# Winograd-form seven-product scheme for the second column half of the last down-projection group, with combined-weight tiles and reworked weight order

A Trainium2 kernel in Tile, reviewed for correctness before it was run.

## The reference

~~~python
import jax, jax.numpy as jnp
from jax import lax
import numpy as np
D_MODEL = 1024
BATCH = 1
SEQ = 1024
DEPTH = 1
DEC_BATCH = 8
DEC_SEQ = 8
PAST_LEN = 8192
PAGE_SIZE = 128
MIX_W = D_MODEL
GROUP_W = MIX_W // 2
N_HEADS_A = 8
N_HEADS_B = 8
HEAD_DIM = GROUP_W // N_HEADS_A
K_A = 3
K_B = 31
IN_COLS = 5 * GROUP_W
D_FF = ((8 * D_MODEL // 3 + 255) // 256) * 256
EPS = 1e-6
kernel_name = "hybrid_shortconv_conformer_decode_step"
def rmsnorm(x, g):
    xf = x.astype(jnp.float32)
    r = xf * lax.rsqrt(jnp.mean(xf * xf, axis=-1, keepdims=True) + EPS)
    return (r * g.astype(jnp.float32)).astype(x.dtype)
def layernorm(x, g, b):
    xf = x.astype(jnp.float32)
    mu = jnp.mean(xf, axis=-1, keepdims=True)
    xc = xf - mu
    var = jnp.mean(xc * xc, axis=-1, keepdims=True)
    r = xc * lax.rsqrt(var + EPS) * g.astype(jnp.float32) + b.astype(jnp.float32)
    return r.astype(x.dtype)
def causal_dwconv(u, hist, w):
    k, c = w.shape
    up = jnp.concatenate([hist.astype(u.dtype), u], axis=1)
    y = lax.conv_general_dilated(up, w.astype(u.dtype)[:, None, :], window_strides=(1,),
                                 padding='VALID', dimension_numbers=('NWC', 'WIO', 'NWC'),
                                 feature_group_count=c)
    return y, up[:, up.shape[1] - (k - 1):]
def layer(x, hist_a, hist_b, g_mix, w_in, conv_a_w, conv_b_w, conv_b_bias, ln_b_g, ln_b_b,
          w_out, g_ffn, w_gate, w_up, w_down):
    h = rmsnorm(x, g_mix)
    z = jnp.einsum('btd,dc->btc', h, w_in)
    b_gate, c_gate, v, glu_val, glu_gate = jnp.split(z, 5, axis=-1)
    conv_a, new_a = causal_dwconv(c_gate * v, hist_a, conv_a_w)
    y_a = b_gate * conv_a
    u_b = glu_val * jax.nn.sigmoid(glu_gate)
    conv_b, new_b = causal_dwconv(u_b, hist_b, conv_b_w)
    y_b = jax.nn.silu(layernorm(conv_b + conv_b_bias.astype(conv_b.dtype), ln_b_g, ln_b_b))
    x = x + jnp.einsum('btc,cd->btd', jnp.concatenate([y_a, y_b], axis=-1), w_out)
    h2 = rmsnorm(x, g_ffn)
    f = jax.nn.silu(jnp.einsum('btd,df->btf', h2, w_gate)) * jnp.einsum('btd,df->btf', h2, w_up)
    x = x + jnp.einsum('btf,fd->btd', f, w_down)
    return x, new_a, new_b
def setup_inputs(seed: int = 0) -> dict:
    key = jax.random.key(seed)
    ks = jax.random.split(key, 20)
    f32 = jnp.float32
    nrm = lambda k, s, sc: (jax.random.normal(k, s, f32) * sc).astype(f32)
    return {
        "x_prompt": nrm(ks[0], (BATCH, SEQ, D_MODEL), 1.0),
        "x_sample": nrm(ks[1], (DEC_BATCH, DEC_SEQ, D_MODEL), 1.0),
        "state_conv_a": nrm(ks[2], (DEPTH, DEC_BATCH, K_A - 1, GROUP_W), 1.0),
        "state_conv_b": nrm(ks[3], (DEPTH, DEC_BATCH, K_B - 1, GROUP_W), 1.0),
        "g_mix": 1.0 + nrm(ks[4], (DEPTH, D_MODEL), 0.1),
        "w_in": nrm(ks[5], (DEPTH, D_MODEL, IN_COLS), D_MODEL ** -0.5),
        "conv_a_w": nrm(ks[6], (DEPTH, K_A, GROUP_W), K_A ** -0.5),
        "conv_b_w": nrm(ks[7], (DEPTH, K_B, GROUP_W), K_B ** -0.5),
        "conv_b_bias": nrm(ks[8], (DEPTH, GROUP_W), 0.02),
        "ln_b_g": 1.0 + nrm(ks[9], (DEPTH, GROUP_W), 0.1),
        "ln_b_b": nrm(ks[10], (DEPTH, GROUP_W), 0.02),
        "w_out": nrm(ks[11], (DEPTH, MIX_W, D_MODEL), MIX_W ** -0.5),
        "g_ffn": 1.0 + nrm(ks[12], (DEPTH, D_MODEL), 0.1),
        "w_gate": nrm(ks[13], (DEPTH, D_MODEL, D_FF), D_MODEL ** -0.5),
        "w_up": nrm(ks[14], (DEPTH, D_MODEL, D_FF), D_MODEL ** -0.5),
        "w_down": nrm(ks[15], (DEPTH, D_FF, D_MODEL), D_FF ** -0.5),
        "g_final": 1.0 + nrm(ks[16], (D_MODEL,), 0.1),
    }
def reference(x_prompt, x_sample, state_conv_a, state_conv_b, g_mix, w_in, conv_a_w, conv_b_w,
              conv_b_bias, ln_b_g, ln_b_b, w_out, g_ffn, w_gate, w_up, w_down, g_final):
    xp, xs = x_prompt, x_sample
    bp = x_prompt.shape[0]
    pa, pb, sa, sb = [], [], [], []
    for l in range(DEPTH):
        params = (g_mix[l], w_in[l], conv_a_w[l], conv_b_w[l], conv_b_bias[l], ln_b_g[l], ln_b_b[l],
                  w_out[l], g_ffn[l], w_gate[l], w_up[l], w_down[l])
        za = jnp.zeros((bp, K_A - 1, GROUP_W), xp.dtype)
        zb = jnp.zeros((bp, K_B - 1, GROUP_W), xp.dtype)
        xp, npa, npb = layer(xp, za, zb, *params)
        xs, nsa, nsb = layer(xs, state_conv_a[l], state_conv_b[l], *params)
        pa.append(npa); pb.append(npb); sa.append(nsa); sb.append(nsb)
    y_prompt = rmsnorm(xp, g_final)
    y_sample = rmsnorm(xs, g_final)
    new_conv_a_prompt = jnp.stack(pa, axis=0)
    new_conv_b_prompt = jnp.stack(pb, axis=0)
    new_conv_a_sample = jnp.stack(sa, axis=0)
    new_conv_b_sample = jnp.stack(sb, axis=0)
    return (y_prompt, y_sample, new_conv_a_prompt, new_conv_b_prompt, new_conv_a_sample, new_conv_b_sample)
_drawn_inputs = setup_inputs
def setup_inputs(seed=0):
    import zlib
    import numpy as np
    out = dict(_drawn_inputs(seed))
    spreads = {}
    factors = {'conv_b_bias': 4.107, 'ln_b_b': 7.375}
    for name, (base, spread) in spreads.items():
        noise = np.random.default_rng([zlib.crc32(name.encode()), seed]).standard_normal(out[name].shape)
        drawn = base * np.exp(spread * noise) if base else spread * noise
        out[name] = __import__('jax').numpy.asarray(drawn.astype(out[name].dtype))
    for name, factor in factors.items():
        out[name] = (out[name] * factor).astype(out[name].dtype)
    return out
~~~

## The kernel before

This version passed the check below.

Parts that the change does not touch are left out, as marked.

~~~python
from contextlib import ExitStack
import concourse.bass as bass
import concourse.tile as tile
from concourse import mybir
from concourse._compat import with_exitstack
F16 = mybir.dt.float16
F32 = mybir.dt.float32
AF = mybir.ActivationFunctionType
ALU = mybir.AluOpType
P = 128
D = 1024
KB = D // P
GW = 512
NJ = GW // P
DFF = 2816
NF = DFF // P
KA = 3
KBW = 31
TP = 1024
SB = 8
ST = 8
TS = SB * ST
T = TP + TS
HA = KA - 1
HB = KBW - 1
EPS = 1e-6
HT = T // 2
CW = 272
NC = T // CW
WSC = 128.0
ASC = 4.0
PG1, PG2, PG3 = 0, 8, 16
PCA = 24
PCB = PCA + NJ * KA
PBI = PCB + NJ * KBW
PLG = PBI + NJ
PLB = PLG + NJ
NPAR = PLB + NJ
ORDER = [b for j in range(NJ) for b in (16 + j, 12 + j)] + [
    b for j in range(NJ) for b in (4 + j, 8 + j, j)
]
GROUPS = [(0, 6), (6, 12), (12, 18), (18, 22)]
NST = HA + HB + SB * HA + SB * HB
FIRST = [(0, 128), (128, 144)] + [(c * CW, CW) for c in range(1, NC)]
NEARLY, NWIDE = 3, 1
LAST = [(0, 272), (272, 272)]
LAST_PE, LAST_POOL = (1, 2), (2, 5)
SUMS_AT = {HT: 0.6, CW: 0.8}
PAIR = [(0, 0), (0, 1), (1, 0), (1, 1)]
TRIPLE = [(0, 0), (0, 1), (1, 0), (1, 1), (2, 0), (2, 1)]
NE = 2
WS = 512
NSLOT = 8
AHEAD = 12
NHALF = 18
STARTUP = """
SQ00 SQ01 HV00 WH0 HV01 HV02 ST00 WL0 RY0 RM0 SQ11 N00 N01 SQ10 N02 T06 WH1 HP10 T00 T04 T02
HI06 T03 HI00 T01 HP11 HI02 T05 HI04 HI03 WL1 HI01 ST10 WH2 ST11 T07 LP00 LO03 LO02 RM1 LO04 RY1
HI05 LO01 N10 HI07 LO06 SQ21 N11 LO05 N12 M00h0 WL2 SQ20 T12 LP07 M01h0 WH3 HV20 M02h0 HI12
M01h1 T10 LP12 T15 HI10 HP21 T13 M00h1 HI15 T11 SQ30 T17 M02h1 WL3 HI13 M03h0 ST20 HI11 SQ31 T16
# ... lines 61 to 71 left out
NACT, OTHERS = 2, 0.4
PART1, PART2, PART3 = (0.8, 0.95), (0.9, 0.9), 0.95
NPART, NBEG = 3, 3
ORDER1 = (*range(NPART, KB), *range(NPART))
LASTG = len(GROUPS) - 1
SEVEN = [
    ("A11", "B11", "X"),
    ("S2", "T2", "Y"),
    ("S1", "T1", "Z"),
    ("S3", "T3", "Y"),
    ("A12", "B21", "X"),
    ("S4", "B22", "Z"),
    ("A22", "T4", "Y"),
]
SEVEN_DOWN = [SEVEN[i] for i in (1, 0, 2, 3, 4, 5, 6)]
# ... lines 87 to 91 left out
def trunk(ctx, tc, x, par, sta, stb, w_in, w_o, w_gu, w_ds, w_dl, y, st_out):
    nc = tc.nc
    pe, act, dve, gps = nc.tensor, nc.scalar, nc.vector, nc.gpsimd
    cst = ctx.enter_context(tc.tile_pool(name="cst", bufs=1))
    upool = ctx.enter_context(tc.tile_pool(name="upool", bufs=18))
    wp = ctx.enter_context(tc.tile_pool(name="wp", bufs=2))
    sm = ctx.enter_context(tc.tile_pool(name="sm", bufs=11))
    early = ExitStack()
    ctx.callback(early.close)
    vpool = early.enter_context(tc.tile_pool(name="vpool", bufs=9))
# ... lines 102 to 109 left out
    def unit(shape, dt=F32):
        return upool.tile(shape, dt, tag="u", name=nm("u"))
    def unit_v(shape, dt=F32):
        return vpool.tile(shape, dt, tag="v", name=nm("v"))
    def small():
        return sm.tile([P, HT], F32, tag="s", name=nm("s"))
    psum = {}
    def cut_banks(part, key, name):
        part.close()
        psum[key] = part.enter_context(
            tc.tile_pool(name=name, bufs=1, space=bass.MemoryType.PSUM)
# ... lines 121 to 124 left out
    def bank():
        k = "aabbaa"[psum["n"] % 6]
        psum["n"] += 1
        return psum[k].tile([P, 512], F32, tag="one", name=nm("one"), bufs=4 if k == "a" else 2)
    def bank2():
        k = psum["turns"][psum["n"] % len(psum["turns"])]
        psum["n"] += 1
        return psum[k].tile(
            [P, 2, 512], F32, tag="two", name=nm("two"), bufs=psum["turns"].count(k)
        )
    def conv_banks():
        return psum["b"].tile([P, TP], F32, tag="cv", name=nm("cv"), bufs=2)
    def stat_banks():
        if psum["phase"] == "rest":
            return bank2()
        if psum["phase"] == "tail":
            return psum["b"].tile([P, 1, 512], F32, tag="stat", name=nm("stat"), bufs=2)
        if psum["phase"] == "first":
            return psum["b"].tile([P, 1, 512], F32, tag="stat", name=nm("stat"), bufs=2)
        return psum["b"].tile([P, 2, 512], F32, tag="stat", name=nm("stat"))
    def prm(i):
        return par_t[:, i : i + 1]
    def load_w(src, n, resident=False):
        if resident:
            wf = unit([P, 1024])
        else:
            wf = wp.tile([P, 4 * WS], F32, tag="wf", name=nm("wf"))
# ... lines 152 to 155 left out
    def split_w(wf, resident=False, on_pool=False):
# ... lines 157 to 159 left out
        else:
            whl = wp.tile([P, 2, WS], F16, tag="whl", name=nm("whl"), bufs=NSLOT)
# ... lines 162 to 169 left out
    midway = []
    def products(outs, terms, first=True, last=True, part=(0, None), low_last=False):
        todo = [(i, q) for i in range(len(terms)) for q in range(3)]
        if low_last:
# ... lines 174 to 176 left out
        for n, (i, q) in enumerate(todo):
# ... lines 178 to 183 left out
            for out, (hl, t0) in zip(outs, acts):
# ... lines 185 to 191 left out
                )
    def pair_products(acc, terms, **kw):
        products([acc[:, i, :CW] for i in range(2)], terms, **kw)
    def high(hi, tmp):
        act.activation(hi, tmp, AF.Copy)
    def low(lo, tmp, hi, eng=dve):
        eng.tensor_tensor(lo, tmp, hi, ALU.subtract)
    def column_sums(parts):
        st = stat_banks()
        if len(parts[0].shape) == 3:
# ... lines 202 to 212 left out
    def like(ap, t):
        return t[:, : ap.shape[1]] if len(ap.shape) == 2 else halves(t[:, : 2 * ap.shape[2]])
    def rstd_steps(sums, inv_n, scale, tiles=None):
        m, y0, t1, r = tiles or (like(sums, small()) for _ in range(4))
        act.activation(y0, sums, AF.Abs_reciprocal_sqrt, bias=epst[:, 0:1], scale=inv_n)
# ... lines 218 to 223 left out
        return newton
    def rstd_kept(sums, inv_n, scale, copied=False):
        y0 = like(sums, small())
        t = like(sums, small()) if copied else sums
# ... lines 228 to 238 left out
        return newton
    def add_with(eps, o, sq):
        if eps:
            dve.scalar_tensor_tensor(o, o, eps, sq, ALU.add, ALU.add)
        else:
            dve.tensor_tensor(o, o, sq, ALU.add)
    xt = cst.tile([P, KB, T], F32, name="xt")
    par_t = cst.tile([P, NPAR], F32, name="par_t")
    ones = cst.tile([P, P], F32, name="ones")
    epst = cst.tile([P, 1], F32, name="epst")
    three_halves = cst.tile([P, 1], F32, name="three_halves")
    dum = cst.tile([P, 1], F32, name="dum")
    sacc = cst.tile([P, NJ, SB, ST], F32, name="sacc")
# ... lines 252 to 254 left out
    act.activation(dum[:, 0:1], epst[:, 0:1], AF.Abs_reciprocal_sqrt)
    def load_x(t0, cw):
        nc.sync.dma_start(
            xt[:, :, t0 : t0 + cw], x[:, :, t0 : t0 + cw].rearrange("k p t -> p k t")
        )
    def first_load(i):
        return load_w(w_in[i // 2, :, (i % 2) * 1024 : (i % 2 + 1) * 1024], 1024, resident=True)
    gps.dma_start(par_t, par)
    w4f = []
    for what, i in (
        ("x", 0), ("w", 0), ("x", 1), ("w", 1), ("w", 2), ("x", 2), ("w", 3), ("x", 3), ("x", 4)
    ):
        if what == "x":
            load_x(*FIRST[i])
        else:
# ... lines 270 to 275 left out
    def run(steps):
        for _ in steps:
            pass
    raws = [(w_in[i], 2048, True) for i in range(2, 10)]
    entries = [dict(raw=r, off=WS * q, n=WS) for r in range(8) for q in range(4)]
    W_IN = 0
    W_O = {}
    for s, b in [(0, b) for b in range(KB)] + [(1, b) for b in ORDER1]:
        if b >= NPART and s:
            W_O[s, b] = W_O[0, b]
            continue
        if b % 2 == 0 or s and b == NPART:
            raws.append((w_o[b // 2], 2048, s == 0 and b < 2 * (NPART // 2 + 1)))
        r, o, e = len(raws) - 1, (b % 2) * 1024, len(entries)
        if b < NPART:
            W_O[s, b] = [(e + q, 0) for q in range(2)]
            entries += [dict(raw=r, off=o + WS * q, n=WS) for q in range(2)]
        else:
            W_O[s, b] = [(e, q * WS) for q in range(2)]
            entries.append(dict(raw=r, off=o, n=1024, resident=True))
    W_GU, W_DN = {}, {}
    def gate_up_entries(n):
        W_GU[n] = len(entries)
        if n < NE:
            entries.extend(dict(raw=len(raws), off=WS * q, n=WS) for q in range(4))
        else:
            entries.extend(dict(raw=len(raws), strassen=a[0], n=WS) for a in SEVEN)
        raws.append((w_gu[n], 2048, False))
    for n in range(GROUPS[0][1]):
        gate_up_entries(n)
    for g, (n0, n1) in enumerate(GROUPS):
        if g < LASTG:
            gate_up_entries(n1)
            wd = (n1 - n0) * P // 2
            for p in range(KB // 2):
                W_DN[g, p] = len(entries)
                entries += [dict(raw=len(raws), strassen=a[0], n=wd) for a in SEVEN_DOWN]
                raws.append((w_ds[g, p], 4 * wd, False))
            for n in range(n1 + 1, GROUPS[g + 1][1]):
                gate_up_entries(n)
        else:
            for b in range(KB):
                W_DN[g, b] = len(entries)
                entries.append(dict(raw=len(raws), off=WS * (b % 4), n=WS))
                if b % 4 == 3:
                    raws.append((w_dl[b // 4], 2048, False))
    scaled, loaded, sums = set(), {}, {}
    whl = {}
    late = []
    def prepare(i):
        e = entries[i]
        r = e["raw"]
        for q in (r, r + 1) if r > 1 else (r,):
            if q < len(raws) and q not in loaded:
                loaded[q] = load_w(*raws[q][:2])
        raw = loaded[r]
        later = i > 0 and entries[i - 1]["raw"] == r
        for q in (r, r + 1) if later else (r,):
            if q < len(raws) and raws[q][2] and q not in scaled:
                scaled.add(q)
                scale_w(loaded[q][:, : raws[q][1]])
        name = e.get("strassen")
        if name is None:
            o, n = e["off"], e["n"]
            return split_w(raw[:, o : o + n], e.get("resident") and unit_v, raws[r][2])
        n = e["n"]
        a11, a12, a21, a22 = (raw[:, n * q : n * (q + 1)] for q in range(4))
        if name == "S2":
            s1, s2 = (small()[:, :n] for _ in range(2))
            gps.tensor_tensor(s1, a21, a22, ALU.add)
            gps.tensor_tensor(s2, s1, a11, ALU.subtract)
            sums["S1"], sums["S2"] = s1, s2
            src = s2
        elif name == "S1":
            src = sums["S1"]
        elif name == "S3":
            gps.tensor_tensor(a21, a11, a21, ALU.subtract)
            src = a21
        elif name == "S4":
            src = sums["S2"]
            gps.tensor_tensor(src, a12, src, ALU.subtract)
        else:
            src = {"A11": a11, "A12": a12, "A22": a22}[name]
        return split_w(src)
    tasks = []
    marks = {}
    def add(ws, emit, post, *bg):
        tasks.append((ws, emit, post, bg))
    def flush():
        now = list(late)
        late.clear()
        for fn in now:
            more = fn()
            if more:
                late.append(more)
    live, at = set(), {}
    def fill_one(t, first=None):
        i = len(at)
        if i == len(entries) or first is not None and first[i] > t + AHEAD:
            return False
        res = entries[i].get("resident", False)
        if res and t < marks["out"] or not res and len(live) == NSLOT:
            return False
        whl[i], fn = prepare(i)
        at[i] = t
        late.append(fn)
        if not res:
            live.add(i)
        return True
    def fill(t, n):
        while len(at) < n:
            fill_one(t)
        flush()
    def run_tasks():
        first, last = {}, {}
        for t, (ws, *_) in enumerate(tasks):
            for w in ws:
                first.setdefault(w, t)
                last[w] = t
        for t, (ws, emit, post, bg) in enumerate(tasks):
            flush()
            for _ in range(2):
                if not fill_one(t, first):
                    break
            while any(w not in whl for w in ws):
                assert fill_one(t, first)
            if any(at[w] == t for w in ws):
                flush()
            out = emit()
            fn = post(out)
            if fn:
                late.append(fn)
            for b in bg:
                b()
            live.difference_update({w for w in live if last[w] == t})
        while late:
            flush()
    class Stream:
        def __init__(self, steps):
            self.steps, self.owed = steps, 0.0
        def __call__(self, n):
            self.owed += n
            while self.owed >= 1:
                self.owed -= 1
                if next(self.steps, self) is self:
                    self.owed = 0.0
                    return
    IN_SC = 1.0 / (WSC * ASC)
    up = []
    cb = []
    ssteps = []
    def pieces(acc, flat, pr, sa, t0):
        out = []
        for i in range(acc.shape[1]):
# ... lines 430 to 432 left out
            if n < CW:
                v = lambda z: z[:, n:CW].rearrange("p (b t) -> p b t", b=SB)
                out.append((sa, v(a), v(f)))
        if acc.shape[1] == 2 and t0 + 2 * CW <= TP:
            o = pr[:, t0 : t0 + 2 * CW]
            return [(halves(o), acc[:, :, :CW], flat)]
        return out
    def value_evac(j, acc, sg, t0):
        for o, a, f in pieces(acc, sg, up[j][:, HB:], us[j // 2][:, j % 2, :, HB:], t0):
            dve.scalar_tensor_tensor(o, a, IN_SC, f, ALU.mult, ALU.mult)
    def new_u():
        u = unit([P, HB + TP])
        gps.memset(u[:, :HB], 0.0)
        up.append(u)
    def prompt_taps():
        for j0 in range(0, NJ, 2):
            order = [(k, j) for k in range(NACT, KBW) for j in (j0, j0 + 1)]
            cv = [conv_banks() for _ in range(2)]
            for k, j in order:
# ... lines 452 to 460 left out
                if k == KBW - 1:
                    while j not in first_taps:
                        others(1)
                    gps.tensor_tensor(o_, o_, first_taps.pop(j), ALU.add)
                yield
    def act_taps():
        for j in range(NJ):
            while j not in u_full:
                yield
            for k in range(NACT):
# ... lines 471 to 553 left out
    def first_rstd(s, which):
# ... lines 555 to 569 left out
        else:
            dve.scalar_tensor_tensor(st, t1, 1.5 * ASC, y0, ALU.add, ALU.mult)
    def first_norm(s, k, part):
        hk = h[k][:, :, chunk(s)]
        if part == "T":
# ... lines 575 to 580 left out
        else:
            low(hk[:, 1], of_k.pop((s, k)), hk[:, 0], gps if part == "LP" else dve)
    def first_task(s, i, part):
        t0, cw = FIRST[s]
        c, o = t0 // CW, t0 % CW
# ... lines 586 to 642 left out
    def in_task(i, hf):
        ws = [W_IN + 2 * i, W_IN + 2 * i + 1]
        t0 = hf * HT
        def emit():
            acc = bank2()
            pair_products(
# ... lines 649 to 664 left out
    for j in range(2, NJ):
        for q, hf in PAIR:
            def post(acc, j=j, q=q, hf=hf):
                if q == 0:
                    if hf == 0:
# ... lines 670 to 735 left out
    def layer_norm():
# ... lines 737 to 746 left out
        for s in range(2):
# ... lines 748 to 752 left out
            got = []
            def first(tot=tot, s=s, c=c, got=got):
                if s == 0:
                    begin("out", "aab")
# ... lines 757 to 787 left out
    ln = Stream(layer_norm())
    def out_task(b, s, *bg, part=None):
        ws = W_O[s, b]
        def terms(ks):
            out = []
            for k in ks:
# ... lines 794 to 800 left out
        def emit_b():
# ... lines 802 to 807 left out
            return acc
        def emit():
            acc = bank2()
            pair_products(acc, terms(range(KB)))
            return acc
        def post(acc):
            o = quarter(xt[:, b], s)
            dve.scalar_tensor_tensor(o, acc[:, :, :CW], IN_SC, o, ALU.mult, ALU.add)
# ... lines 816 to 825 left out
    def add_square(key, b, s):
# ... lines 827 to 833 left out
        eps = EPS * D / P if len(others) == 1 else None
        return lambda: add_with(eps, o, sq)
    def operand(name, kp):
        return ops[name][kp // 2], (kp % 2) * HT
    pend = []
    def put(name, u, s, t):
        hl = [quarter(ops[name][u][:, i], s) for i in range(2)]
        high(hl[0], t)
        pend.append((hl[1], t, hl[0]))
    def settle(n):
        while len(pend) > n:
            low(*pend.pop(0))
    tqs = {}
    def second_norm(s):
# ... lines 848 to 850 left out
        midway.append((PART3, sums))
        while not got:
            yield
        r = got[0]()
        for name in ("B11", "B12", "B21", "B22"):
            if name not in ops:
                ops[name] = [unit([P, 2, T], F16) for _ in range(2)]
        for u in range(2):
            for q in range(2):
                tq = tqs[s, u, q] = (unit if (s, u, q) == (0, 0, 0) else unit_v)([P, 2, 2, CW])
                for kk in range(2):
                    k = 4 * q + 2 * u + kk
                    dve.scalar_tensor_tensor(
                        tq[:, kk], quarter(xt[:, k], s), prm(PG2 + k), r, ALU.mult, ALU.mult
                    )
                for hf in range(2):
# ... lines 867 to 871 left out
    def combinations(s):
        for name in ("T1", "T2", "T3", "T4"):
            if name not in ops:
                ops[name] = [unit([P, 2, T], F16) for _ in range(2)]
        for u in range(2):
            (b11, b12), (b21, b22) = ([tqs[s, u, q][:, :, hf] for hf in range(2)] for q in range(2))
            t = {}
            for name, a, b in (
                ("T3", b22, b12), ("T1", b12, b11), ("T2", b22, "T1"), ("T4", b21, "T2")
            ):
                t[name] = halves(small())
                dve.tensor_tensor(t[name], a, t.get(b, b) if isinstance(b, str) else b, ALU.subtract)
                put(name, u, s, t[name])
                settle(1)
                yield
        settle(0)
        yield
    halfp = {}
    def half(shape, dt=F32):
        return halfp["pool"].tile(shape, dt, tag="h", name=nm("h"))
    fop, fl, kept = {}, {}, {}
    fu = {}
    def f_done(n, hf, c):
        g = next(i for i, (_, n1) in enumerate(GROUPS) if n < n1)
        i, odd = divmod(n - GROUPS[g][0], 2)
        if g == LASTG:
            hl = fl[n, hf] = half([P, 2, HT], F16)
            high(hl[:, 0], c)
            return lambda: low(hl[:, 1], c, hl[:, 0]) and None
        o = fop.setdefault((g, i), {})
        def new(name):
            if i:
                o[name] = half([P, 2, HT], F16)
            else:
                pair = {"T1": "T2", "T2": "T1", "T3": "T4", "T4": "T3", "B21": "B22", "B22": "B21"}
                if name == "B11" or g == 0 and name in ("T3", "T4"):
                    o[name] = half([P, 2, HT], F16)
                elif ("pair", name) in o:
                    o[name] = o["pair", name]
                else:
                    two = unit([P, 2, 2, HT], F16)
                    o[name], o["pair", pair[name]] = two[:, 0], two[:, 1]
            return o[name]
        def put_f(name, t):
            hl = new(name)
            high(hl[:, 0], t)
            return lambda: low(hl[:, 1], t, hl[:, 0])
        if not odd:
            if hf == 1:
                kept["B12", g, i] = c
                return None
            b12 = kept["B12", g, i]
            t1 = kept["T1", g, i] = small()
            dve.tensor_tensor(t1, b12, c, ALU.subtract)
            todo = [put_f("B11", c), put_f("T1", t1)]
            def go():
                for fn in todo:
                    fn()
            return go
        if hf == 1:
            t3, t2 = kept["B12", g, i], kept["T1", g, i]
            fn1 = put_f("B22", c)
            dve.tensor_tensor(t3, c, t3, ALU.subtract)
            dve.tensor_tensor(t2, c, t2, ALU.subtract)
            fn2 = put_f("T3", t3)
            fn3 = put_f("T2", t2)
            def go():
                fn1()
                fn2()
                return lambda: fn3() and None
            return go
        t2 = kept["T1", g, i]
        fn1 = put_f("B21", c)
        def go():
            fn1()
            dve.tensor_tensor(c, c, t2, ALU.subtract)
            fn2 = put_f("T4", c)
            return lambda: fn2() and None
        return go
    def plain_task(n, q, s, *bg):
        ws = [W_GU[n] + 2 * q, W_GU[n] + 2 * q + 1]
        def emit():
            acc = bank2()
            terms = []
            for k in range(KB):
                acts = [operand(f"B{k // 4 + 1}{hf + 1}", k % 4) for hf in range(2)]
                terms.append(
                    (whl[ws[k // 4]], (k % 4) * P, [(hl, c0 + s * CW) for hl, c0 in acts])
                )
            pair_products(acc, terms)
            return acc
        def post(acc):
            if q == 0:
                if n not in fu:
# ... lines 966 to 974 left out
    def begin_strassen():
        begin("rest", "aabb")
        early.close()
        halfp["pool"] = ctx.enter_context(tc.tile_pool(name="halfp", bufs=NHALF))
        for n in range(NE):
            for hf in (1, 0):
                def start(n=n, hf=hf):
                    return f_done(n, hf, fu[n][:, hf * HT : (hf + 1) * HT])
                def delayed(k, fn):
                    return fn() if k == 0 else (lambda: delayed(k - 1, fn))
                late.append(lambda k=3 * (2 * n + 1 - hf), fn=start: delayed(k, fn))
    def strassen_tasks(n):
        bk = {}
        def gated(c, hf, sg):
            def go():
                dve.scalar_tensor_tensor(c, c, ASC, sg, ALU.mult, ALU.mult)
                return f_done(n, hf, c.rearrange("p h w -> p (h w)"))
# ... lines 992 to 996 left out
        def task(p):
            w = W_GU[n] + p
            _, b_, a_ = SEVEN[p]
            fresh = p < 3
            def emit():
                if psum["phase"] != "rest":
                    begin_strassen()
# ... lines 1004 to 1010 left out
            def post(_):
                X, Y, Z = (bk[a][:, :, :CW] if a in bk else None for a in "XYZ")
# ... lines 1013 to 1038 left out
    for b in range(NPART):
        out_task(b, 0, lambda: ln(1) if 0 not in ln_done else None, part="a")
    for b in range(KB):
        def bg(b=b):
            if b >= NPART:
                ln(1 if b < KB - 1 else 100)
            if b == KB - 1:
                sn[0](1)
        out_task(b, 0, bg, part="b" if b < NPART else None)
    for i, b in enumerate(ORDER1):
        def bg(i=i):
            if i < 5:
                sn[0](1)
            else:
                sn[0](100)
                comb[0](2)
            if i == KB - 1:
                sn[1](1)
        out_task(b, 1, bg)
    for s in range(2):
        for n in range(NE):
            for q in range(2):
                def bg(i=2 * n + q, s=s):
                    if s == 0:
                        comb[0](2 if i < 3 else 100)
                        sn[1]((1, 1, 2, 100)[i])
                    else:
                        comb[1](2.5 if i < 3 else 100)
                plain_task(n, q, s, bg)
    def down_strassen(g, p):
        bk = {}
        m = (GROUPS[g][1] - GROUPS[g][0]) // 2
        def task(q):
            w = W_DN[g, p] + q
            _, b_, a_ = SEVEN_DOWN[q]
            fresh = q < 3
            def emit():
                if fresh:
                    bk[a_] = bank2()
                terms = []
                for i in range(m):
                    hl = fop[g, i][b_]
                    terms.append((whl[w], i * P, [(hl, 0), (hl, CW)]))
                pair_products(bk[a_], terms, first=fresh, last=q >= 4)
            def to_x(r, hf):
                o = halves(xt[:, 2 * p + r, hf * HT : (hf + 1) * HT])
                dve.scalar_tensor_tensor(o, bk[a_][:, :, :CW], IN_SC, o, ALU.mult, ALU.add)
            def post(_):
                for r, hf in (
                    ((0, 1),),
                    ((0, 1), (1, 0), (1, 1)),
                    ((1, 1),),
                    ((1, 1),),
                    ((0, 0),),
                    ((0, 1),),
                    ((1, 0),),
                )[q]:
                    to_x(r, hf)
            add([w], emit, post)
        for q in range(7):
            task(q)
    def last_products(acc, b, t0, cw, ks=None, **kw):
        n0, n1 = GROUPS[LASTG]
        w = whl[W_DN[LASTG, b]]
        n = min(cw, CW)
        outs = [acc[:, i, :n] for i in range(cw // n)]
        hf, o = divmod(t0, HT)
        terms = [
            (w, (k - n0) * P, [(fl[k, hf], o + i * n) for i in range(cw // n)])
            for k in ks or range(n0, n1)
        ]
        products(outs, terms, **kw)
    def shaped(ap):
        return halves(ap) if ap.shape[1] == HT else ap
    def last_post(b, t0, cw):
        def post(acc):
            cols = slice(t0, t0 + cw)
            o = shaped(xt[:, b, cols])
            a = acc[:, :, :CW] if cw == HT else acc[:, 0, :cw]
            dve.scalar_tensor_tensor(o, a, IN_SC, o, ALU.mult, ALU.add)
            hf = t0 // HT
            wide = cw == HT
            if wide and hf not in squares:
                squares[hf] = keep_sq = small()
                act.activation(keep_sq, xt[:, b, cols], AF.Square)
                return None
            sq = small()[:, :cw]
            act.activation(sq, xt[:, b, cols], AF.Square)
            n_pe = LAST_PE[t0 == LAST[-1][0]]
            if b >= KB - n_pe:
                parts.setdefault(t0, []).append(sq)
                return None
            c = squares[hf][:, t0 - hf * HT : t0 - hf * HT + cw]
            if wide or b < KB - n_pe - 1:
                return lambda: gps.tensor_tensor(c, c, sq, ALU.add) and None
            return lambda: add_with(EPS * D / P, c, sq)
        return post
    def last_task(b, t0, cw, *bg):
        def emit():
            if (b, t0) == (NWIDE + 1, LAST[0][0]):
                begin("tail", "aabb")
            if psum["phase"] == "rest" or psum["n"] % 4 < 2:
                acc = bank2()
            else:
                acc = psum["b"].tile([P, 1, 512], F32, tag="one", name=nm("one"), bufs=2)
                psum["n"] += 1
            last_products(acc, b, t0, cw)
            return acc
        add([W_DN[LASTG, b]], emit, last_post(b, t0, cw), *bg)
    squares, parts = {}, {}
    def final_norm(t0, cw, fast):
        hf = t0 // HT
        cols = slice(t0, t0 + cw)
        got = []
        def sums():
            c = squares[hf][:, t0 - hf * HT : t0 - hf * HT + cw]
            st = column_sums([shaped(p) for p in [c] + parts.pop(t0, [])])
            got.append(rstd_steps(st, 1.0 / D, 1.0) if cw == HT else rstd_kept(st, 1.0 / D, 1.0, fast))
        if fast:
            sums()
        else:
            if cw < HT:
                yield
            midway.append((SUMS_AT[cw], sums))
            while not got:
                yield
        if fast:
            for k in LAST_POOL:
                act.activation(xt[:, k, cols], xt[:, k, cols], AF.Copy, scale=prm(PG3 + k))
        r = got[0]()
        if fast:
            r, rs = r
        for k in range(KB):
            o = shaped(xt[:, k, cols])
            if fast and k in LAST_POOL:
                gps.tensor_tensor(o, o, rs, ALU.mult)
            else:
                dve.scalar_tensor_tensor(o, o, prm(PG3 + k), r, ALU.mult, ALU.mult)
            n = 2 if fast else 4
            if k % n == n - 1:
                nc.sync.dma_start(
                    y[k + 1 - n : k + 1, :, cols].rearrange("k p t -> p k t"),
                    xt[:, k + 1 - n : k + 1, cols],
                )
            if k % 2 == 1 or not fast:
                yield
    def last_group():
        n0, n1 = GROUPS[LASTG]
        def part_task(b, part):
            def emit():
                if part == "a":
                    keep["last", b] = bank2()
                acc = keep["last", b]
                ks = range(n0, n1 - 1) if part == "a" else [n1 - 1]
                last_products(acc, b, HT, HT, ks, first=part == "a", last=part == "b")
                return acc
            add([W_DN[LASTG, b]], emit, last_post(b, HT, HT) if part == "b" else lambda _: None)
        for part in "ab":
            for b in range(NEARLY):
                part_task(b, part)
        for b in range(NEARLY, KB):
            last_task(b, HT, HT)
        norms = [Stream(final_norm(HT, HT, False))]
        for b in range(NWIDE):
            last_task(b, 0, HT, lambda: norms[0](1))
        for t0, cw in LAST:
            for b in range(NWIDE, KB):
                def bg(b=b, t0=t0, cw=cw):
                    for st in norms:
                        st(1)
                    if b == KB - 1:
                        norms.append(Stream(final_norm(t0, cw, t0 == LAST[-1][0])))
                        if t0 == LAST[-1][0]:
                            for st in norms:
                                st(100)
                last_task(b, t0, cw, bg)
    for n in range(NE, GROUPS[0][1]):
        strassen_tasks(n)
    for g, (n0, n1) in enumerate(GROUPS[:-1]):
        strassen_tasks(n1)
        for p in range(KB // 2):
            down_strassen(g, p)
        for n in range(n1 + 1, GROUPS[g + 1][1]):
            strassen_tasks(n)
    last_group()
    run_tasks()
def kernel(**inputs):
    import numpy as np
    import concourse.bacc as bacc
    from concourse.bass_utils import run_bass_kernel_spmd
    a = {k: np.asarray(v) for k, v in inputs.items()}
    def cols(v):
        return np.asarray(v).reshape(-1, P).T
    def tiles(w):
        k, m = w.shape
        return w.reshape(k // P, P, m // P, P).transpose(2, 1, 0, 3).reshape(m // P, P, k)
    def joined(t, j):
        n, p, m = t.shape
        return t.reshape(n // j, j, p, m).transpose(0, 2, 1, 3).reshape(n // j, p, j * m)
    def quads(w):
        t = tiles(w).reshape(KB // 2, 2, P, -1, 2, P).transpose(0, 2, 1, 4, 3, 5)
        return t.reshape(KB // 2, P, -1)
    xs = np.concatenate([a["x_prompt"].reshape(TP, D), a["x_sample"].reshape(TS, D)], 0)
    par = np.concatenate(
        [cols(a["g_mix"]), cols(a["g_ffn"]), cols(a["g_final"])]
        + [a["conv_a_w"][0].reshape(KA, NJ, P).transpose(2, 1, 0).reshape(P, -1)]
        + [a["conv_b_w"][0].reshape(KBW, NJ, P).transpose(2, 0, 1).reshape(P, -1)]
        + [cols(a["conv_b_bias"]), cols(a["ln_b_g"]), cols(a["ln_b_b"])],
        1,
    )
    def hist(s, n):
        s = s[0].reshape(SB, n, NJ, P).transpose(3, 2, 0, 1)
        z = np.zeros((P, NJ, SB, n + ST), s.dtype)
        z[:, :, :, :n] = s
        return z
    arrays = {
        "x": xs.T.reshape(KB, P, T),
        "par": par,
        "sta": hist(a["state_conv_a"], HA),
        "stb": hist(a["state_conv_b"], HB),
        "w_in": joined(tiles(a["w_in"][0])[ORDER], 2),
        "w_o": joined(tiles(a["w_out"][0]), 2),
        "w_gu": np.concatenate([tiles(a["w_gate"][0]), tiles(a["w_up"][0])], 2),
        "w_ds": np.stack([quads(a["w_down"][0][n0 * P : n1 * P]) for n0, n1 in GROUPS[:-1]]),
        "w_dl": joined(tiles(a["w_down"][0][GROUPS[-1][0] * P :]), 4),
    }
    arrays = {k: np.ascontiguousarray(v) for k, v in arrays.items()}
    nc = bacc.Bacc("TRN2", target_bir_lowering=False, num_devices=1)
    aps = {
        k: nc.dram_tensor(k, v.shape, mybir.dt.from_np(v.dtype), kind="ExternalInput").ap()
        for k, v in arrays.items()
    }
    y = nc.dram_tensor("y", (KB, P, T), F32, kind="ExternalOutput").ap()
    st = nc.dram_tensor("st", (P, NJ, NST), F32, kind="ExternalOutput").ap()
    with tile.TileContext(nc) as tc:
        trunk(tc, **aps, y=y, st_out=st)
    r = run_bass_kernel_spmd(nc, [arrays], core_ids=[0]).results[0]
    out = np.asarray(r["y"]).reshape(D, T).T
    s = np.asarray(r["st"]).transpose(2, 1, 0).reshape(NST, GW)
    e = [HA, HA + HB, HA + HB + SB * HA]
    c = np.ascontiguousarray
    return (
        c(out[:TP]).reshape(1, TP, D),
        c(out[TP:]).reshape(SB, ST, D),
        c(s[: e[0]]).reshape(1, 1, HA, GW),
        c(s[e[0] : e[1]]).reshape(1, 1, HB, GW),
        c(s[e[1] : e[2]]).reshape(1, SB, HA, GW),
        c(s[e[2] :]).reshape(1, SB, HB, GW),
    )
~~~

## The change

The last group's down projection on columns `HT..T` used plain products. It now uses the seven-product scheme of the other groups, splitting those columns into two `CW` blocks and pairing even and odd f blocks. Weight combinations S1/S2 and S3/S4 are built on the Pool engine and kept in spare `half` slots, while the plain `D` tiles stay resident for the first column half. Four pairs of output blocks run in staged tasks, so the early stages cover the latency of the last f block and the squares for the final norm start early.

~~~diff
--- before.py
+++ after.py
@@ -41,9 +41,10 @@
 ]
 GROUPS = [(0, 6), (6, 12), (12, 18), (18, 22)]
 NST = HA + HB + SB * HA + SB * HB
 FIRST = [(0, 128), (128, 144)] + [(c * CW, CW) for c in range(1, NC)]
-NEARLY, NWIDE = 3, 1
+NWIDE = 1
+NSUMS = 5
 LAST = [(0, 272), (272, 272)]
 LAST_PE, LAST_POOL = (1, 2), (2, 5)
 SUMS_AT = {HT: 0.6, CW: 0.8}
 PAIR = [(0, 0), (0, 1), (1, 0), (1, 1)]
@@ -313,13 +314,19 @@
                 raws.append((w_ds[g, p], 4 * wd, False))
             for n in range(n1 + 1, GROUPS[g + 1][1]):
                 gate_up_entries(n)
         else:
-            for b in range(KB):
-                W_DN[g, b] = len(entries)
-                entries.append(dict(raw=len(raws), off=WS * (b % 4), n=WS))
-                if b % 4 == 3:
-                    raws.append((w_dl[b // 4], 2048, False))
+            for what in "D0 S0 D2 S1 D4 S2 U0 D1 U1 D3 D6 S3 U2 D5 U3 D7".split():
+                d = int(what[1])
+                p = d // 2 if what[0] == "D" else d
+                W_DN[g, what] = len(entries)
+                e = dict(raw=len(raws) + p // 2, off=2 * WS * (p % 2), n=WS)
+                if what[0] == "D":
+                    e["off"] += WS * (d % 2)
+                else:
+                    e.update(strassen=what[0], resident="half")
+                entries.append(e)
+            raws += [(w_dl[i], 2048, False) for i in range(2)]
     scaled, loaded, sums = set(), {}, {}
     whl = {}
     late = []
     def prepare(i):
@@ -338,8 +345,21 @@
         if name is None:
             o, n = e["off"], e["n"]
             return split_w(raw[:, o : o + n], e.get("resident") and unit_v, raws[r][2])
         n = e["n"]
+        if name in "SU":
+            m = n // 2
+            a11, a12, a21, a22 = (raw[:, e["off"] + m * q :][:, :m] for q in range(4))
+            both = small()[:, :n]
+            one, two = both[:, :m], both[:, m:]
+            if name == "S":
+                gps.tensor_tensor(one, a21, a22, ALU.add)
+                gps.tensor_tensor(two, one, a11, ALU.subtract)
+            else:
+                gps.tensor_tensor(one, a11, a21, ALU.subtract)
+                gps.tensor_tensor(two, a12, a22, ALU.subtract)
+                gps.tensor_tensor(two, two, one, ALU.add)
+            return split_w(both, half)
         a11, a12, a21, a22 = (raw[:, n * q : n * (q + 1)] for q in range(4))
         if name == "S2":
             s1, s2 = (small()[:, :n] for _ in range(2))
             gps.tensor_tensor(s1, a21, a22, ALU.add)
@@ -367,21 +387,26 @@
         for fn in now:
             more = fn()
             if more:
                 late.append(more)
-    live, at = set(), {}
+    live, live_sums, at = set(), set(), {}
     def fill_one(t, first=None):
         i = len(at)
         if i == len(entries) or first is not None and first[i] > t + AHEAD:
             return False
         res = entries[i].get("resident", False)
-        if res and t < marks["out"] or not res and len(live) == NSLOT:
+        if res == "half":
+            if len(live_sums) == NSUMS:
+                return False
+        elif res and t < marks["out"] or not res and len(live) == NSLOT:
             return False
         whl[i], fn = prepare(i)
         at[i] = t
         late.append(fn)
         if not res:
             live.add(i)
+        elif res == "half":
+            live_sums.add(i)
         return True
     def fill(t, n):
         while len(at) < n:
             fill_one(t)
@@ -406,9 +431,10 @@
             if fn:
                 late.append(fn)
             for b in bg:
                 b()
-            live.difference_update({w for w in live if last[w] == t})
+            for held in (live, live_sums):
+                held.difference_update({w for w in held if last[w] == t})
         while late:
             flush()
     class Stream:
         def __init__(self, steps):
@@ -890,15 +916,45 @@
     def half(shape, dt=F32):
         return halfp["pool"].tile(shape, dt, tag="h", name=nm("h"))
     fop, fl, kept = {}, {}, {}
     fu = {}
+    def last_operands(i, odd, c, hl):
+        low(hl[:, 1], c, hl[:, 0])
+        c1, c2 = c[:, :CW], c[:, CW:HT]
+        def put_t(k, name, t):
+            o = fop[LASTG, i, name] = tops[i, k // 2][:, :, (k % 2) * CW :][:, :, :CW]
+            high(o[:, 0], t)
+            return lambda: low(o[:, 1], t, o[:, 0])
+        if not odd:
+            for k in range(2):
+                tops[i, k] = half([P, 2, HT], F16)
+            t1 = small()[:, :CW]
+            dve.tensor_tensor(t1, c2, c1, ALU.subtract)
+            kept["T1", LASTG, i], kept["B12", LASTG, i] = t1, c2
+            fn = put_t(0, "T1", t1)
+            return lambda: fn() and None
+        t2, t3 = kept["T1", LASTG, i], kept["B12", LASTG, i]
+        dve.tensor_tensor(t2, c2, t2, ALU.subtract)
+        fn2 = put_t(1, "T2", t2)
+        dve.tensor_tensor(t3, c2, t3, ALU.subtract)
+        fn3 = put_t(2, "T3", t3)
+        dve.tensor_tensor(c1, c1, t2, ALU.subtract)
+        fn4 = put_t(3, "T4", c1)
+        def go():
+            fn2()
+            fn3()
+            fn4()
+        return go
+    tops = {}
     def f_done(n, hf, c):
         g = next(i for i, (_, n1) in enumerate(GROUPS) if n < n1)
         i, odd = divmod(n - GROUPS[g][0], 2)
         if g == LASTG:
             hl = fl[n, hf] = half([P, 2, HT], F16)
             high(hl[:, 0], c)
-            return lambda: low(hl[:, 1], c, hl[:, 0]) and None
+            if hf == 0:
+                return lambda: low(hl[:, 1], c, hl[:, 0]) and None
+            return lambda: last_operands(i, odd, c, hl)
         o = fop.setdefault((g, i), {})
         def new(name):
             if i:
                 o[name] = half([P, 2, HT], F16)
@@ -1096,44 +1152,107 @@
                     to_x(r, hf)
             add([w], emit, post)
         for q in range(7):
             task(q)
-    def last_products(acc, b, t0, cw, ks=None, **kw):
+    def last_products(acc, b, t0, cw):
         n0, n1 = GROUPS[LASTG]
-        w = whl[W_DN[LASTG, b]]
+        w = whl[W_DN[LASTG, f"D{b}"]]
         n = min(cw, CW)
         outs = [acc[:, i, :n] for i in range(cw // n)]
         hf, o = divmod(t0, HT)
         terms = [
-            (w, (k - n0) * P, [(fl[k, hf], o + i * n) for i in range(cw // n)])
-            for k in ks or range(n0, n1)
+            (w, ((k - n0) // 2 + (k - n0) % 2 * 2) * P, [(fl[k, hf], o + i * n) for i in range(cw // n)])
+            for k in range(n0, n1)
         ]
-        products(outs, terms, **kw)
+        products(outs, terms)
+    def last_seventh(out, p, w_, b_, **kw):
+        what, col = {
+            "A11": (f"D{2 * p}", 0), "A12": (f"D{2 * p}", 1), "A22": (f"D{2 * p + 1}", 1),
+            "S1": (f"S{p}", 0), "S2": (f"S{p}", 1), "S3": (f"U{p}", 0), "S4": (f"U{p}", 1),
+        }[w_]
+        w = whl[W_DN[LASTG, what]]
+        terms = []
+        for i in range(2):
+            if b_[0] == "T":
+                act_ = (fop[LASTG, i, b_], 0)
+            else:
+                act_ = (fl[GROUPS[LASTG][0] + 2 * i + int(b_[1]) - 1, 1], CW * (int(b_[2]) - 1))
+            terms.append((w, (2 * col + i) * P, [act_]))
+        products([out], terms, **kw)
+    def last_pairs(ps, stage):
+        def slots(p):
+            return (
+                (f"D{2 * p}", f"S{p}"), (f"D{2 * p}", f"S{p}"), (f"U{p}",), (f"D{2 * p + 1}",)
+            )[stage]
+        def emit():
+            for p in ps:
+                if stage == 0:
+                    xz = bank2()
+                    bk = keep["last", p] = {"X": xz[:, 0, :CW], "Z": xz[:, 1, :CW]}
+                    last_seventh(bk["X"], p, "A11", "B11", last=False)
+                    last_seventh(bk["Z"], p, "S1", "T1", last=False)
+                    continue
+                bk = keep["last", p]
+                if stage == 1:
+                    if p % 2 == 0:
+                        keep["ys"] = bank2()
+                    bk["Y"] = keep["ys"][:, p % 2, :CW]
+                    last_seventh(bk["X"], p, "A12", "B21", first=False)
+                    last_seventh(bk["Y"], p, "S2", "T2", last=False)
+                elif stage == 2:
+                    last_seventh(bk["Y"], p, "S3", "T3", first=False, last=False)
+                    last_seventh(bk["Z"], p, "S4", "B22", first=False)
+                else:
+                    last_seventh(bk["Y"], p, "A22", "T4", first=False)
+        def post(_):
+            done = []
+            for p in ps:
+                for a, row, q in (
+                    (("X", 0, 1), ("X", 1, 0), ("X", 1, 1), ("Z", 1, 1)),
+                    (("X", 0, 0), ("Y", 0, 1)),
+                    (("Y", 1, 1), ("Z", 0, 1)),
+                    (("Y", 1, 0),),
+                )[stage]:
+                    b = 2 * p + row
+                    o = xt[:, b, HT + q * CW :][:, :CW]
+                    dve.scalar_tensor_tensor(o, keep["last", p][a], IN_SC, o, ALU.mult, ALU.add)
+                if stage > 1:
+                    fn = last_square(2 * p + stage - 2, HT, HT)
+                    if fn:
+                        done.append(fn)
+            def go():
+                for fn in done:
+                    fn()
+            return go
+        add([W_DN[LASTG, w] for p in ps for w in slots(p)], emit, post)
     def shaped(ap):
         return halves(ap) if ap.shape[1] == HT else ap
     def last_post(b, t0, cw):
         def post(acc):
             cols = slice(t0, t0 + cw)
             o = shaped(xt[:, b, cols])
             a = acc[:, :, :CW] if cw == HT else acc[:, 0, :cw]
             dve.scalar_tensor_tensor(o, a, IN_SC, o, ALU.mult, ALU.add)
-            hf = t0 // HT
-            wide = cw == HT
-            if wide and hf not in squares:
-                squares[hf] = keep_sq = small()
-                act.activation(keep_sq, xt[:, b, cols], AF.Square)
-                return None
-            sq = small()[:, :cw]
-            act.activation(sq, xt[:, b, cols], AF.Square)
-            n_pe = LAST_PE[t0 == LAST[-1][0]]
-            if b >= KB - n_pe:
-                parts.setdefault(t0, []).append(sq)
-                return None
-            c = squares[hf][:, t0 - hf * HT : t0 - hf * HT + cw]
-            if wide or b < KB - n_pe - 1:
-                return lambda: gps.tensor_tensor(c, c, sq, ALU.add) and None
-            return lambda: add_with(EPS * D / P, c, sq)
+            return last_square(b, t0, cw)
         return post
+    def last_square(b, t0, cw):
+        cols = slice(t0, t0 + cw)
+        hf = t0 // HT
+        wide = cw == HT
+        if wide and hf not in squares:
+            squares[hf] = keep_sq = small()
+            act.activation(keep_sq, xt[:, b, cols], AF.Square)
+            return None
+        sq = small()[:, :cw]
+        act.activation(sq, xt[:, b, cols], AF.Square)
+        n_pe = LAST_PE[t0 == LAST[-1][0]]
+        if b >= KB - n_pe:
+            parts.setdefault(t0, []).append(sq)
+            return None
+        c = squares[hf][:, t0 - hf * HT : t0 - hf * HT + cw]
+        if wide or b < KB - n_pe - 1:
+            return lambda: gps.tensor_tensor(c, c, sq, ALU.add) and None
+        return lambda: add_with(EPS * D / P, c, sq)
     def last_task(b, t0, cw, *bg):
         def emit():
             if (b, t0) == (NWIDE + 1, LAST[0][0]):
                 begin("tail", "aabb")
@@ -1143,9 +1262,9 @@
                 acc = psum["b"].tile([P, 1, 512], F32, tag="one", name=nm("one"), bufs=2)
                 psum["n"] += 1
             last_products(acc, b, t0, cw)
             return acc
-        add([W_DN[LASTG, b]], emit, last_post(b, t0, cw), *bg)
+        add([W_DN[LASTG, f"D{b}"]], emit, last_post(b, t0, cw), *bg)
     squares, parts = {}, {}
     def final_norm(t0, cw, fast):
         hf = t0 // HT
         cols = slice(t0, t0 + cw)
@@ -1182,23 +1301,17 @@
                 )
             if k % 2 == 1 or not fast:
                 yield
     def last_group():
-        n0, n1 = GROUPS[LASTG]
-        def part_task(b, part):
-            def emit():
-                if part == "a":
-                    keep["last", b] = bank2()
-                acc = keep["last", b]
-                ks = range(n0, n1 - 1) if part == "a" else [n1 - 1]
-                last_products(acc, b, HT, HT, ks, first=part == "a", last=part == "b")
-                return acc
-            add([W_DN[LASTG, b]], emit, last_post(b, HT, HT) if part == "b" else lambda _: None)
-        for part in "ab":
-            for b in range(NEARLY):
-                part_task(b, part)
-        for b in range(NEARLY, KB):
-            last_task(b, HT, HT)
+        for p in range(3):
+            last_pairs([p], 0)
+        for p in (0, 2):
+            if p:
+                last_pairs([3], 0)
+            for stage in (1, 2):
+                for q in (p, p + 1):
+                    last_pairs([q], stage)
+            last_pairs([p, p + 1], 3)
         norms = [Stream(final_norm(HT, HT, False))]
         for b in range(NWIDE):
             last_task(b, 0, HT, lambda: norms[0](1))
         for t0, cw in LAST:
@@ -1234,8 +1347,11 @@
         return w.reshape(k // P, P, m // P, P).transpose(2, 1, 0, 3).reshape(m // P, P, k)
     def joined(t, j):
         n, p, m = t.shape
         return t.reshape(n // j, j, p, m).transpose(0, 2, 1, 3).reshape(n // j, p, j * m)
+    def last_tiles(w):
+        t = tiles(w).reshape(KB, P, -1, 2, P)
+        return t.transpose(0, 1, 3, 2, 4).reshape(KB, P, -1)
     def quads(w):
         t = tiles(w).reshape(KB // 2, 2, P, -1, 2, P).transpose(0, 2, 1, 4, 3, 5)
         return t.reshape(KB // 2, P, -1)
     xs = np.concatenate([a["x_prompt"].reshape(TP, D), a["x_sample"].reshape(TS, D)], 0)
@@ -1259,9 +1375,9 @@
         "w_in": joined(tiles(a["w_in"][0])[ORDER], 2),
         "w_o": joined(tiles(a["w_out"][0]), 2),
         "w_gu": np.concatenate([tiles(a["w_gate"][0]), tiles(a["w_up"][0])], 2),
         "w_ds": np.stack([quads(a["w_down"][0][n0 * P : n1 * P]) for n0, n1 in GROUPS[:-1]]),
-        "w_dl": joined(tiles(a["w_down"][0][GROUPS[-1][0] * P :]), 4),
+        "w_dl": joined(last_tiles(a["w_down"][0][GROUPS[-1][0] * P :]), 4),
     }
     arrays = {k: np.ascontiguousarray(v) for k, v in arrays.items()}
     nc = bacc.Bacc("TRN2", target_bir_lowering=False, num_devices=1)
     aps = {
~~~

## The check

The check is the build for the chip, then a run in the instruction-level simulator with its race detector on. The run must end, and the outputs must be finite and agree with the reference within bounds. The ways it can end:

A. it passes
B. a data race: two accesses to the same memory (SBUF, PSUM or DRAM) that nothing orders, a PSUM bank conflict among them
C. a semaphore race: a wait that different increments can meet, or an increment or clear that is not ordered with a wait and can change what the wait sees
D. deadlock or hang: instructions wait on each other for ever, whether the build finds the cycle, the simulator stops, or the run times out
E. NaN or inf turns up in an output or on the way
F. wrong values: finite, but they differ from the reference by more than the check allows
G. a read of memory that was never written or still holds another tile's data, or an access out of bounds
H. the build refuses the kernel: no space, an operand or instruction that the hardware rules do not allow, or a check of the builder such as low-precision accumulation
I. the chip stops the program with an error

## The review, before the run

**Algebra.**
- `last_operands` forms T1=B12−B11, T2=B22−T1, T3=B22−B12 and T4=B21−T2.
- `prepare` forms S1=a21+a22, S2=S1−a11 and S3=a11−a21. It forms S4 as (a12−a22)+S3, which equals a12−S2.
- Stage 0 adds X=P1 to (0,1), (1,0) and (1,1), and Z=S1T1 to (1,1).
- Stage 1 adds X=P1+A12B21 to (0,0), and Y=S2T2 to (0,1).
- Stage 2 adds Y+S3T3 to (1,1), and Z+S4B22 to (0,1).
- Stage 3 adds Y+A22T4 to (1,0).
- All four quadrants match `down_strassen`.

**Layout.** `last_tiles` orders the K blocks odd-major, so k−n0 = 0,1,2,3 lands at block 0,2,1,3. `last_products` uses `(k - n0) // 2 + (k - n0) % 2 * 2`, and `last_seventh` uses `2 * col + i`. Both agree with it. The a11..a22 slices are 256 wide at `1024*(p%2)`, which is correct, and the new sums do not overwrite the raw tile that D1, D3 and the others read later.

**Operands in time.** If block 21's hf=1 result follows the other seven-product evacuations, it is ready after p5, two tasks before `last_pairs([0], 0)`. The gate runs at the next flush, `last_operands` at the flush of task 0, and the T2..T4 lows at the flush of task 1. Stage 0 needs only even blocks and T1. B21 and T2 are first read at task 3, so one or two further deferral steps would still be safe.

**In-place reuse.** `t2`, `t3` and `c1` are overwritten only after the reads that need the old values. The `low` of `c` is the first line of `last_operands`. T1's low is traced about a whole block earlier.

**`half` slots (18), the tightest count.**
- Group 2 holds 1+7+7=15 until its down products finish.
- Block 18 adds `fl[18,1]`, `fl[18,0]` and `tops[0,0]`, making exactly 18.
- `tops[0,1]` takes a slot only at its first write, which is T3 in block 19, after group 2's down tasks.
- At the end there are 8 `fl` + 4 `tops` + 5 sums = 17.

**Weight slots.** The eight D tiles fill `NSLOT=8`, and block 21's entries have retired before task 0. With `NSUMS=5`, the tiles S0 S1 S2 U0 U1 may all be live. S3 is needed at task 8, while S0 and S1 retire at tasks 3 and 4 and U0 and U1 at 5 and 6. U2 and U3 follow easily. Entries that come early in the list, D1 before U1 and D5 before U3, fit too, so the `assert fill_one` holds. Both raw tiles fit the two `wf` buffers, and no later raw displaces them.

**PSUM.** Stage 0 takes three `bank2` tiles and `ys` the fourth. Pair 3's tile reuses pair 0's turn, and pair 0's Z was read at task 5. The second `ys` reuses pair 1's turn, done at task 6. X, Z and each Y have their own bank, so a starting matmul clears no other group's bits (the Trainium skill, "PSUM — Partial Sum Buffer"). Reads in the middle of a group were already used by `down_strassen`, and the tracked dependencies order evacuation before the next accumulation.

**Small tiles (11).** A combined-weight entry uses one small tile and frees it at the next flush, where S1/S2 used two. The kept T1 and B12 match earlier groups. Squares add one persistent tile and at most two temporaries.

**Final norm.** Squares come in the order b=0,2,1,3,4,6,5,7. b=0 seeds `squares[1]`, b=7 goes to `parts`, and the last Pool add is traced at the next flush, before `column_sums`.

**Numerics.** Scales are those of the other groups. The combined weights go through `split_w` with `on_pool` false, as the other sums do, and magnitudes are far inside fp16.

**Least trusted.** The exact fit of 18 `half` slots at block 18, and the unseen `resident` branch of `split_w`, which must size its tile from the input (512, where earlier resident tiles were 1024). Resident weights with the third raw flag false already occur for `w_o`, so scaling should follow `on_pool`, not residency.

Chances: A 82%, B 2%, C 1%, D 5%, E 1%, F 4%, G 2%, H 3%, I 0%.

Forecast: A

## The result

The version passed the check.

## An earlier try

An earlier version of this change deadlocked:

~~~text
DeadlockException: Deadlock detected!
Tile h992_11217 (needed by I-11218, InstActivation from kernel.py::166) is waiting for a slot of tag 'h' of pool 'halfp' (bufs=18); all of that tag's slots are held by h860_9765, h862_9795, h863_9796, h865_9802, h934_10659, h936_10697, h953_10888, h955_10918, h956_10919, h958_10925, h967_10972, h972_11008, h975_11041, h979_11078, h984_11115, h985_11146, h987_11152, h988_11188.
If the tiles on a line above must be live at the same time, raise bufs= for their tag or give some of them another tag.
  line 1382, in kernel: with tile.TileContext(nc) as tc:
~~~

From that version to this one:

~~~diff
--- before.py
+++ after.py
@@ -37,18 +37,19 @@
 PLB = PLG + NJ
 NPAR = PLB + NJ
 ORDER = [b for j in range(NJ) for b in (16 + j, 12 + j)] + [
     b for j in range(NJ) for b in (4 + j, 8 + j, j)
 ]
 GROUPS = [(0, 6), (6, 12), (12, 18), (18, 22)]
 NST = HA + HB + SB * HA + SB * HB
 FIRST = [(0, 128), (128, 144)] + [(c * CW, CW) for c in range(1, NC)]
 NWIDE = 1
+NSUMS = 5
 LAST = [(0, 272), (272, 272)]
 LAST_PE, LAST_POOL = (1, 2), (2, 5)
 SUMS_AT = {HT: 0.6, CW: 0.8}
 PAIR = [(0, 0), (0, 1), (1, 0), (1, 1)]
 TRIPLE = [(0, 0), (0, 1), (1, 0), (1, 1), (2, 0), (2, 1)]
 NE = 2
 WS = 512
 NSLOT = 8
 AHEAD = 12
@@ -381,31 +382,36 @@
     def add(ws, emit, post, *bg):
         tasks.append((ws, emit, post, bg))
     def flush():
         now = list(late)
         late.clear()
         for fn in now:
             more = fn()
             if more:
                 late.append(more)
-    live, at = set(), {}
+    live, live_sums, at = set(), set(), {}
     def fill_one(t, first=None):
         i = len(at)
         if i == len(entries) or first is not None and first[i] > t + AHEAD:
             return False
         res = entries[i].get("resident", False)
-        if res and t < marks["out"] or not res and len(live) == NSLOT:
+        if res == "half":
+            if len(live_sums) == NSUMS:
+                return False
+        elif res and t < marks["out"] or not res and len(live) == NSLOT:
             return False
         whl[i], fn = prepare(i)
         at[i] = t
         late.append(fn)
         if not res:
             live.add(i)
+        elif res == "half":
+            live_sums.add(i)
         return True
     def fill(t, n):
         while len(at) < n:
             fill_one(t)
         flush()
     def run_tasks():
         first, last = {}, {}
         for t, (ws, *_) in enumerate(tasks):
             for w in ws:
@@ -420,19 +426,20 @@
                 assert fill_one(t, first)
             if any(at[w] == t for w in ws):
                 flush()
             out = emit()
             fn = post(out)
             if fn:
                 late.append(fn)
             for b in bg:
                 b()
-            live.difference_update({w for w in live if last[w] == t})
+            for held in (live, live_sums):
+                held.difference_update({w for w in held if last[w] == t})
         while late:
             flush()
     class Stream:
         def __init__(self, steps):
             self.steps, self.owed = steps, 0.0
         def __call__(self, n):
             self.owed += n
             while self.owed >= 1:
                 self.owed -= 1
~~~

## Why

**The `half` slots decide it, and the earlier try shows this.** That version lacked only the `live_sums` account and deadlocked on tag `h` with `bufs=18`. The waiter is an activation from line 166. By the marked line ranges, that line lies inside `split_w`, so the waiting tile is a weight tile, not an `fl` operand.

There, `"half"` counted only as a true `res`, so it met `res and t < marks["out"]` and no slot limit. Entries could be traced up to `AHEAD = 12` tasks before use.

Without a limit, the end of the kernel may want 8 `fl`, 4 `tops` and 8 sums: 20 tiles for 18 slots. Beside the twelve operands there is room for six sums. The seventh in list order is `U2`, first read at pair task 11. The first sum to retire is `S0`, whose last reader is task 3 (pair 0, stage 1).

In code order, a look-ahead write traced before task 3 stands ahead of the reads that free `S0`. If later work needed for those reads queues behind that write, neither side moves. The message fits this, but which tile each of the 18 names is, and which instruction closes the cycle, is not counted out.

**What the limit does.** `if len(live_sums) == NSUMS:` refuses a sixth sum, and `held.difference_update(...)` retires one only after its last reading task has been traced. For its slot, a new sum therefore waits on reads that stand earlier in the code. The bound is 8+4+5 = 17. `S3` can be filled once task 3 has retired `S0`, in time for task 8. `U2` and `U3` follow after tasks 4 and 5, for tasks 11 and 12.

**Block 18 is tighter.** Group 2 holds 1+7+7 = 15. `fl[18,1]`, `fl[18,0]` and `tops[0,0]` make 18. `tops[0,1]` is first written with T3 in block 19, after group 2's down products. A first write to `tops[0,1]` in block 18 would need a nineteenth slot (not run).

**Weights.** The eight `D` tiles stay live for the first column half and fill `NSLOT = 8`. Sums counted in `live` as well would have to share those eight slots with them.

**Values.**
- `a12 - a22 + (a11 - a21)` is S4.
- `last_tiles` puts even K blocks before odd ones, and `(k - n0) // 2 + (k - n0) % 2 * 2` reads them back. The old index would pair blocks 19 and 20 with each other's weights (not run).
- In `last_operands`, `low(hl[:, 1], c, hl[:, 0])` precedes the in-place T4 on `c1`. The other order would corrupt the low half of B21 (not run).

**PSUM.** `xz[:, 0]` and `xz[:, 1]` are 512 fp32 apart, so X and Z lie in different banks. A group that starts in one leaves the other's bits set. The fifth `bank2` comes back to pair 0's pool turn, whose Z was last read at task 5. Tile's dependencies order the mid-group reads.

**Not settled.** The evidence does not show whether a limit of six would pass, what the left-out lines of `split_w` and `scale_w` do, or how far the outputs stay from the bounds.

## On a chip

The PSUM page (Trainium skill, "PSUM — Partial Sum Buffer") says that one group clearing another's bits gives wrong numbers and no error, so the bank separation of X, Y and Z, read here from the code, matters equally on a chip. The ScalarE page ("ScalarE: Activation LUTs") gives activation results as table fits. How the simulator models those, and what margin is left on a chip, nothing shown tells.

## The review in hindsight

The forecast was right. The deciding step was the slot count: "At the end there are 8 `fl` + 4 `tops` + 5 sums = 17", joined with the retirement order "S0 and S1 retire at tasks 3 and 4 and U0 and U1 at 5 and 6". The earlier try failed in just this resource, and the review named the `half` slots as the tightest count.

One emphasis could be better. The closing paragraph put the exact fit at block 18 first among the doubts and did not say what happens without `NSUMS`. Counting the uncapped case (8+4+8 = 20 against 18) would have shown that without the `live_sums` lines the tiles can outnumber the slots.

The remark that `split_w` must size its resident tile from the input concerns lines not printed. It was fairly marked as unseen, and the pass is consistent with it.

## What to carry to other kernels

When look-ahead code allocates from a pool that also holds long-lived operands, give that kind of entry its own live count. Retire it at the last reader in code order, and check operands plus limit against `bufs`. A gate that only tests whether an entry is "resident" can let every entry in: here that could come to 20 tiles for 18 slots, and the build reported a deadlock. For each limit, also check that the next entry becomes admissible before the task that needs it.
